# A change to a kernel

A Trainium2 kernel in raw Bass for eight cores. Each change is traced through the code before it is run; then its result is given, and at the end why.

## The inputs

From the reference program:

~~~python
D_MODEL = 1024
BATCH = 8
SEQ = 4096
DEPTH = 2
N_MIXERS = 2
D_FF = 2816
CONV_WIDTH = 31
ATTN_GROUPS = ((128, 1), (512, 4), (2048, 16))
N_GROUPS = len(ATTN_GROUPS)
HEADS_PER_GROUP = 8
HEAD_DIM = 128
QKV_COLS = N_GROUPS * 3 * HEADS_PER_GROUP * HEAD_DIM
ATTN_OUT = HEADS_PER_GROUP * HEAD_DIM
ATTN_BLOCK = 128
NORM_EPS = 1e-6
N_CONV_LAYERS = (DEPTH + N_MIXERS - 1) // N_MIXERS
N_ATTN_LAYERS = DEPTH // N_MIXERS
kernel_name = "hybrid_conformer_conv_dilated_attn_macaron"
def setup_inputs(seed: int = 0) -> dict:
    key = jax.random.key(seed)
    ks = jax.random.split(key, 16)
    nrm = lambda k, shape, scale: jax.random.normal(k, shape, jnp.float32) * scale
    return {
        "x": nrm(ks[0], (BATCH, SEQ, D_MODEL), 1.0),
        "norm_g": 1.0 + nrm(ks[1], (DEPTH, 3, D_MODEL), 0.02),
        "ffn_w_in": nrm(ks[2], (DEPTH, 2, D_MODEL, 2 * D_FF), D_MODEL ** -0.5),
        "ffn_w_out": nrm(ks[3], (DEPTH, 2, D_FF, D_MODEL), D_FF ** -0.5),
        "conv_w_pw1": nrm(ks[4], (N_CONV_LAYERS, D_MODEL, 2 * D_MODEL), D_MODEL ** -0.5),
        "conv_b_pw1": nrm(ks[5], (N_CONV_LAYERS, 2 * D_MODEL), 0.01),
        "conv_w_dw": nrm(ks[6], (N_CONV_LAYERS, CONV_WIDTH, D_MODEL), CONV_WIDTH ** -0.5),
        "conv_b_dw": nrm(ks[7], (N_CONV_LAYERS, D_MODEL), 0.01),
        "conv_norm_g": 1.0 + nrm(ks[8], (N_CONV_LAYERS, D_MODEL), 0.02),
        "conv_w_pw2": nrm(ks[9], (N_CONV_LAYERS, D_MODEL, D_MODEL), D_MODEL ** -0.5),
        "conv_b_pw2": nrm(ks[10], (N_CONV_LAYERS, D_MODEL), 0.01),
        "attn_w_qkv": nrm(ks[11], (N_ATTN_LAYERS, D_MODEL, QKV_COLS), D_MODEL ** -0.5),
        "attn_q_norm": 1.0 + nrm(ks[12], (N_ATTN_LAYERS, N_GROUPS, HEAD_DIM), 0.02),
        "attn_k_norm": 1.0 + nrm(ks[13], (N_ATTN_LAYERS, N_GROUPS, HEAD_DIM), 0.02),
        "attn_w_o": nrm(ks[14], (N_ATTN_LAYERS, ATTN_OUT, D_MODEL), ATTN_OUT ** -0.5),
    }
~~~

## The kernel

This version passes the check below. Parts that the changes do not touch are left out, as marked.

~~~python
import collections
import contextlib
import numpy as np
import concourse.bass as bass
import concourse.mybir as mybir
from concourse.bass_utils import run_bass_kernel_spmd
F32 = mybir.dt.float32
BF16 = mybir.dt.bfloat16
AF = mybir.ActivationFunctionType
ALU = mybir.AluOpType
P = 128
D = 1024
DC = 8
FF = 2816
FC = 22
T = 512
NHEAD = 8
DIL = (1, 4, 16)
EPS = 1e-6
CW = 31
NEG = -30000.0
# ... lines 22 to 28 stand in the diff
STQ = "act"
class Res:
    __slots__ = ("w", "r")
# ... lines 32 to 34 left out
def mkres(n):
    return [Res() for _ in range(n)]
# ... lines 37 to 40 left out
class Prog:
    ENG = ("pe", "act", "dve", "pool", "sp")
    def __init__(self, nc):
        self.nc = nc
        self.sem = {e: nc.alloc_semaphore(name="cs_" + e) for e in self.ENG if e != "sp"}
# ... lines 46 to 54 left out
    def op(self, eng, fn, reads=(), writes=(), inc=True, chan=None, chain=False):
# ... lines 56 to 75 left out
        for k, (s, v) in evs.items():
            if eng != "sp" and s is self.sem[eng]:
# ... lines 78 to 82 left out
            waits.append((s, v))
# ... lines 84 to 95 left out
        self.q[eng].append((waits, fn, incs))
# ... lines 97 to 105 left out
    def barrier(self):
        evs = []
        for e in self.ENG:
            if e != "sp" and self.cnt[e] > 0:
                evs.append((self.sem[e], self.cnt[e]))
        for c in self.chans:
            if c.n > 0:
                evs.append((c.sem, c.n * 16))
        for e in self.ENG:
            waits = []
            for s, v in evs:
                if e != "sp" and s is self.sem[e]:
# ... lines 118 to 121 left out
                waits.append((s, v))
            self.q[e].append((waits, None, None))
# ... lines 124 to 143 left out
class Bank:
    def __init__(self, t):
        self.t = t
        self.res = Res()
class WStream:
    def __init__(self, K, kind, slots, plan):
        self.K = K
        self.kind = kind
        self.slots = slots
        self.sres = mkres(len(slots))
# ... lines 154 to 164 left out
    def acquire(self):
        k = self.pos
        self.pos += 1
        assert k < self.released + len(self.slots)
        self.K.wforce(self, k)
        n = len(self.slots)
        return self.slots[k % n], self.sres[k % n]
    def release(self):
        self.released += 1
# ... lines 174 to 178 left out
    def issue(self):
        K = self.K
        pg = K.pg
# ... lines 182 to 184 left out
        idx = self.plan[k]
        slot, sres, ch = self.slots[s], self.sres[s], self.chs[s]
        conv = K.convA if self.kind == "A" else K.convB
        scr = K.wA if self.kind == "A" else K.wB
        scr_res = K.wA_res if self.kind == "A" else K.wB_res
        nel = 2048 if self.kind == "A" else K.srcB(idx)[1] * 128
        if idx in conv:
# ... lines 192 to 202 left out
        st = K.load_part(self.kind, idx, k0, k1)
        def finish(age0=len(K.loads)):
            K.cast_part(slot[:, k0 * w:k1 * w], st, (k1 - k0) * w, sres)
            if last:
# ... lines 207 to 213 stand in the diff
            conv.add(idx)
            self.part = 0
            self.filled += 1
        else:
            self.part += 1
class Kern:
# ... lines 220 to 226 stand in the diff
        self.stage_i = 0
        self.conv_i = 0
        self.cst_i = 0
        self.loads = collections.deque()
        self.bg = collections.deque()
        self.bg2 = collections.deque()
# ... lines 233 to 239 stand in the diff
        self.build()
    def srcA(self, idx):
        if idx < 88:
            li, j = divmod(idx, 22)
# ... lines 244 to 247 left out
        if idx < 120:
            g, hh = divmod(idx - 96, 8)
            return self.d_qkv, g * 3072 + hh * 128, g * 3072 + 1024 + hh * 128
        g, pr = divmod(idx - 120, 4)
# ... lines 252 to 266 left out
    def load_part(self, kind, idx, k0, k1):
        pg = self.pg
        s = self.stage_i % NST
        self.stage_i += 1
        st, stres, ch = self.stageF[s], self.stage_res[s], self.stage_ch[s]
        if kind == "A":
            src, ca, cb = self.srcA(idx)
            sv = src.rearrange("(a p) c -> p a c", p=P)
# ... lines 275 to 282 left out
        else:
            src, kc, c0 = self.srcB(idx)
            sv = src.rearrange("(a p) c -> p a c", p=P)
            stv = st[:, 0:(k1 - k0) * 128].rearrange("p (a c) -> p a c", c=128)
            pg.op("sp", lambda e: e.dma_start(out=stv, in_=sv[:, k0:k1, c0:c0 + 128]), writes=[stres], chan=ch)
        return s
# ... lines 289 to 300 stand in the diff
            return act
        if oth.wants():
            return oth
        return act if act.wants() else None
    def blocked(self, ws):
# ... lines 306 to 312 stand in the diff
        while True:
            ws = self.pick()
            if ws is None or self.blocked(ws):
# ... lines 316 to 318 left out
        while k not in ws.done:
# ... lines 320 to 325 left out
    def preconv(self):
# ... lines 327 to 333 left out
        for kind, idx in items:
            conv = self.convA if kind == "A" else self.convB
            scr = self.wA[idx] if kind == "A" else self.wB[idx]
            sres = self.wA_res[idx] if kind == "A" else self.wB_res[idx]
# ... lines 338 to 340 left out
            for k0 in range(0, kc, pn):
# ... lines 342 to 353 left out
                st, stres = self.stageF[s], self.stage_res[s]
# ... lines 355 to 373 left out
    def tick(self, n=1):
        self.wpump()
        self.pump(n)
        self.pump2()
    def drain(self, tag=None):
# ... lines 379 to 387 stand in the diff
        nc, pg, S, NT = self.nc, self.pg, self.S, self.NT
        op = pg.op
        self.d_x = self.dram_in("x", [S, D])
# ... lines 391 to 403 left out
        self.d_out = nc.dram_tensor("out", [S, D], F32, kind="ExternalOutput").ap()
        wA = nc.dram_tensor("wA", [NA, P, 2048], BF16).ap()
        wB = nc.dram_tensor("wB", [NB, P, FF], BF16).ap()
# ... lines 407 to 412 left out
        self.qk_s = nc.dram_tensor("qk_s", [3, 2, NHEAD, P, S], BF16).ap()
        self.v_s = nc.dram_tensor("v_s", [3, S, D], BF16).ap()
# ... lines 415 to 417 left out
        self.dgs_res = mkres(16)
        up_d = nc.dram_tensor("up_d", [2, DC, P, 512], BF16).ap()
        hs_d = nc.dram_tensor("hs_d", [2, DC, P, 512], BF16).ap()
        self.up_d = [[up_d[s][c] for c in range(DC)] for s in range(2)]
        self.hs_d = [[hs_d[s][c] for c in range(DC)] for s in range(2)]
        self.up_res = [mkres(DC) for _ in range(2)]
        self.hs_res = [mkres(DC) for _ in range(2)]
        self.att_res = Res()
# ... lines 426 to 433 stand in the diff
            self.vcol = sb("vcol", [P, DC, NVR], F32)
            self.g32 = sb("g32", [P, DC, 6], F32)
            self.cbias = sb("cbias", [P, 32], F32)
            self.cgain = sb("cgain", [P, 32], F32)
            self.qkcol = sb("qkcol", [P, 6], F32)
            self.epsc = sb("epsc", [P, 2], F32)
# ... lines 440 to 442 left out
            with contextlib.ExitStack() as es:
# ... lines 444 to 470 left out
                op("dve", lambda e, b=b: e.tensor_copy(out=self.qkcol[:, :], in_=b.t[:, 0:6]),
                   reads=[b.res], writes=[self.c_res])
                op("dve", lambda e: e.tensor_scalar(out=self.g32[:, :, 0:6], in0=self.vcol[:, :, 0:6], scalar1=float(np.sqrt(D)),
                                                    scalar2=None, op0=ALU.mult), reads=[self.c_res], writes=[self.c_res])
                pg.barrier()
# ... lines 476 to 497 stand in the diff
                        self.bg2.append(self.preconv())
                    self.ffn_pair(0, 1)
# ... lines 500 to 503 left out
                self.drain()
                while self.bg2:
                    self.pump2()
                self.flush_stores(0)
                pg.barrier()
# ... lines 509 to 520 stand in the diff
                self.ch_xin = [pg.chan(f"xin3_{i}") for i in range(3)]
                self.aot = [self.sbp(f"aot{i}", [P, NHEAD, T], BF16) for i in range(2)]
                self.aot_res = mkres(2)
                self.ch_ao = [pg.chan(f"aoin{i}") for i in range(2)]
                planA, planB = [], []
# ... lines 526 to 538 left out
                for i in range(NT):
                    if i + 1 < NT:
                        self.wo(i + 1)
                    if i + 2 < NT:
                        self.bg.append((("load", i + 2), self.load_a_bg(i + 2)))
                    self.ffn3(i % 3, i % 2)
                    self.bg.append((("out", i), self.store_out(i % 3, i)))
                self.drain()
# ... lines 547 to 553 stand in the diff
        self.xT = [sbp(f"xT{i}", [P, DC, T], F32) for i in range(ns)]
        self.xT_res = [mkres(DC) for _ in range(ns)]
        self.sq = [sbp(f"sq{i}", [P, T], F32) for i in range(2)]
        self.sq_res = mkres(2)
        self.sq_i = 0
        self.acc = [sbp(f"acc{i}", [P, T], F32) for i in range(2)]
        self.acc_res = mkres(2)
        self.accb = [sbp(f"accb{i}", [P, T], BF16) for i in range(2)]
# ... lines 562 to 569 stand in the diff
        self.Gflat = [sbp(f"G{i}", [P, FC * T], BF16) for i in range(ng)]
        self.G = [g[:, :].rearrange("p (j t) -> p j t", t=T) for g in self.Gflat]
        self.cvf = [g[:, 0:16 * T].bitcast(F32).rearrange("p (c t) -> p c t", t=T) for g in self.Gflat]
        self.G_res = [mkres(FC) for _ in range(ng)]
        self.sg = [sbp(f"sg{i}", [P, T], F32) for i in range(2)]
        self.sg_res = mkres(2)
        self.sg_i = 0
    def alloc_phase1(self):
        sbp, pg = self.sbp, self.pg
# ... lines 579 to 581 left out
        NU = 32 * UW
        flat = sbp("cbuf", [P, 2 * NU + 4 * 2304], BF16)
        self.up = [flat[:, s * NU:(s + 1) * NU].rearrange("p (g m) -> p g m", m=UW) for s in range(2)]
        self.up_res_sb = [mkres(DC) for _ in range(2)]
        self.ctabw = flat[:, NU:NU + 2304].bitcast(F32)
        self.cpat = flat[:, NU + 2304:NU + 2368].bitcast(F32)
        self.ctab_res = Res()
        self.dg = [flat[:, 2 * NU + k * 2304:2 * NU + (k + 1) * 2304] for k in range(4)]
        self.dg_res = mkres(4)
# ... lines 591 to 605 stand in the diff
        self.vst_ch = [pg.chan(f"vst{i}") for i in range(4)]
        self.vst_i = 0
        self.ust = [sbp(f"ust{i}", [P, T], BF16) for i in range(4)]
        self.ust_res = mkres(4)
        self.ust_ch = [pg.chan(f"ust{i}") for i in range(4)]
        self.ust_i = 0
        self.up_ch = [[pg.chan(f"up{s}_{i}") for i in range(2)] for s in range(2)]
        self.hp_ch = [[pg.chan(f"hp{s}_{i}") for i in range(2)] for s in range(2)]
        self.hr_ch = [[pg.chan(f"hr{s}_{i}") for i in range(2)] for s in range(2)]
        self.halo = sbp("halo", [P, 32, 8], BF16)
        self.halo_res = Res()
# ... lines 617 to 620 left out
    def build_dg(self):
        op = self.pg.op
        op("sp", lambda e: e.dma_start(out=self.ctabw, in_=self.d_ctab[:, 0:1152]), writes=[self.ctab_res], chan=self.ch_ctab)
        op("sp", lambda e: e.dma_start(out=self.cpat, in_=self.d_ctab[:, 1216:1248]), writes=[self.ctab_res], chan=self.ch_ctab)
# ... lines 625 to 633 stand in the diff
            op(STQ, lambda e, k=k, c=c: e.dma_start(out=self.dg_s[c], in_=self.dg[k]),
               reads=[self.dg_res[k]], writes=[self.dgs_res[c]], chan=self.dg_ch[k])
            yield
    def load_dg(self):
        k = self.dg_i % 4
# ... lines 639 to 645 stand in the diff
        gres = self.G_res[s]
        op("sp", lambda e: e.dma_start(out=xtm, in_=self.d_x[i * T:(i + 1) * T, :].rearrange("(p b) d -> p b d", b=4)),
# ... lines 648 to 650 left out
        for dc in range(DC):
            b = self.bank()
            for tb in range(4):
                op("pe", lambda e, b=b, dc=dc, tb=tb: e.transpose(out=b.t[:, tb * 128:(tb + 1) * 128],
                                                                  in_=xtm[:, tb, dc * 128:(dc + 1) * 128],
                                                                  identity=self.ident_f[:, :]),
                   reads=gres, writes=[b.res], inc=(tb == 3))
            op("dve", lambda e, b=b, dc=dc: e.tensor_copy(out=self.xT[s][:, dc, :], in_=b.t[:, :]),
               reads=[b.res], writes=[self.xT_res[s][dc]])
# ... lines 660 to 668 stand in the diff
                   reads=self.xT_res[s], writes=[self.xs_res[i]], chan=self.ch_xs[s])
    def store_out(self, s, i):
        op = self.pg.op
        for tb in range(4):
# ... lines 673 to 687 left out
            dst = self.d_out[i * T:(i + 1) * T, :].rearrange("(p b) d -> b p d", b=4)[tb]
# ... lines 689 to 696 left out
    def stat_chunk(self, a, src, src_res, dc):
# ... lines 698 to 705 left out
        dst, dres = (self.accb[a], self.accb_res[a]) if dc == DC - 1 else (acc, self.acc_res[a])
        op("pool", lambda e: e.tensor_tensor(out=dst[:, :], in0=acc[:, :], in1=sq[:, :], op=ALU.add),
           reads=[self.acc_res[a], self.sq_res[k]], writes=[dres])
    def stat_close(self, a, lead=1, poly=False):
# ... lines 710 to 716 stand in the diff
                op("pe", lambda e, q=q: e.matmul(b.t[:, 0:128], self.blk_b[:, :], self.accb[a][:, q * 128:(q + 1) * 128],
                                                 start=(q == 0), stop=(q == 3)),
                   reads=[self.accb_res[a], self.c_res], writes=[b.res], inc=(q == 3))
# ... lines 720 to 725 left out
        dst, dres = self.rstd[k], self.rstd_res[k]
        op("act", lambda e: e.activation(out=dst[:, 0:n], in_=b.t[:, 0:n], func=AF.Ln, bias=self.epsc[:, 0:1]),
           reads=[b.res, self.c_res], writes=[dres])
# ... lines 729 to 743 stand in the diff
        for dc in range(DC):
            op("pe", lambda e, dc=dc: e.matmul(b.t[:, :], sv[:, dc, half * 128:(half + 1) * 128], h[:, dc, :],
                                               start=(dc == 0), stop=(dc == DC - 1)),
               reads=[sres, h_res[dc]], writes=[b.res], inc=(dc == DC - 1))
    def order(self, n, lead):
        seq = [(0, k) for k in range(lead)]
        for k in range(n):
            seq.append((1, k))
            if k + lead < n:
                seq.append((0, k + lead))
        return seq
    def ffn_in(self, gs, h, h_res, slot, sres, j):
        op = self.pg.op
        sv = slot[:, :].rearrange("p (a c) -> p a c", c=256)
        bg, bu = self.bank(), self.bank()
# ... lines 759 to 766 left out
    def ffn_out(self, gs, s, slot, sres, dc):
        op = self.pg.op
        xT, xres = self.xT[s], self.xT_res[s]
        sv = slot[:, :].rearrange("p (a c) -> p a c", c=128)
# ... lines 771 to 777 left out
    def ffn_pair(self, li, gnext):
        held = {}
        self.active = "A"
        for s, j in self.order(FC, 3):
            if j == 0:
                self.drain(("norm", s))
# ... lines 784 to 789 left out
        self.active = "B"
        st = [None, None]
        for s, dc in self.order(DC, 2):
# ... lines 793 to 803 left out
    def ffn3(self, s, hs):
        self.drain(("norm", s))
        self.active = "A"
        for j in range(FC):
            slot, sres = self.wsA.acquire()
# ... lines 809 to 811 left out
        self.active = "B"
        for dc in range(DC):
            slot, sres = self.wsB.acquire()
# ... lines 815 to 817 left out
    def pw1(self, s, c, slot, sres):
        op = self.pg.op
        h, h_res = self.h[s], self.h_res[s]
        sv = slot[:, :].rearrange("p (a c) -> p a c", c=256)
        ba, bgt = self.bank(), self.bank()
        self.mm8(bgt, sv, 1, h, h_res, sres)
        self.mm8(ba, sv, 0, h, h_res, sres)
        k = self.sg_i % 2
        self.sg_i += 1
        op("act", lambda e: e.activation(out=self.sg[k][:, :], in_=bgt.t[:, :], func=AF.Sigmoid, bias=self.vcol[:, c, 7:8]),
           reads=[bgt.res, self.c_res], writes=[self.sg_res[k]])
        ui = self.ust_i % 4
        self.ust_i += 1
        ust = self.ust[ui]
# ... lines 832 to 853 stand in the diff
        up, ur = self.up[s], self.up_res_sb[s][c]
        b = self.bank()
        for q in range(4):
            hc = 2 * c + q // 2
            dg = self.dg[hc % 4].rearrange("p (q l c) -> p q l c", q=2, l=LAG)
# ... lines 859 to 863 left out
        cres = [self.G_res[s][2 * c], self.G_res[s][2 * c + 1]]
        cv = self.cvf[s][:, c, :]
        op("dve", lambda e: e.tensor_tensor(out=cv.rearrange("p (q m) -> p q m", q=4), in0=b.t[:, :].rearrange("p (q m) -> p q m", q=4),
# ... lines 867 to 872 stand in the diff
        held = {}
        for _ in range(4):
            self.load_dg()
        st = []
        late = collections.deque()
        def conv(c):
# ... lines 879 to 886 left out
            self.tick()
        for s, c in self.order(DC, 3):
            if c == 0:
# ... lines 890 to 898 stand in the diff
            self.tick()
            if s == 1 and c >= 1:
                conv(c - 1)
        while late:
            late.popleft()()
        conv(DC - 1)
# ... lines 905 to 919 stand in the diff
        op = self.pg.op
# ... lines 921 to 944 stand in the diff
        xT, xres = self.xT[s], self.xT_res[s]
        a = self.new_stat()
        for dc in range(DC):
            slot, sres = self.wsB.acquire()
            sv = slot[:, 0:DC * 128].rearrange("p (a c) -> p a c", c=128)
# ... lines 950 to 956 left out
            self.tick()
        self.bg.append((("norm", s), self.norm_h(a, s, s, 2, 2 if s == 0 else 1)))
    def qk_unit(self, s, i, g, hh, slot, sres):
# ... lines 960 to 1023 stand in the diff
        def rows(dc, tb):
            hd = h[:, dc, :]
            if g < 2:
                return hd[:, tb * 128:(tb + 1) * 128]
            return hd.rearrange("x (n b) -> x b n", b=4)[:, tb]
        for t2 in range(2):
            b = self.bank()
            for q in range(2):
                tb = t2 * 2 + q
                for dc in range(DC):
                    op("pe", lambda e, b=b, dc=dc, tb=tb, q=q: e.matmul(
                        b.t[:, q * 256:(q + 1) * 256], rows(dc, tb), sv[:, dc, :],
                        start=(dc == 0), stop=(dc == DC - 1)),
                       reads=[sres, h_res[dc]], writes=[b.res], inc=(dc == DC - 1 and q == 1))
            outv = self.vst[k][:, t2 * 2:t2 * 2 + 2, :]
            inv = b.t[:, :].rearrange("p (q c) -> p q c", c=256)
            op("dve", lambda e, outv=outv, inv=inv: e.tensor_copy(out=outv, in_=inv), reads=[b.res], writes=[self.vst_res[k]])
        c0 = pr * 256
        def store():
# ... lines 1043 to 1065 stand in the diff
            if s == 0:
                held[k] = self.wsA.acquire()
            kind, g, u = units[k]
# ... lines 1069 to 1085 stand in the diff
        op = self.pg.op
        s, k = i % 3, i % 2
        op("sp", lambda e: e.dma_start(out=self.xT[s][:, :, :].rearrange("p a t -> p (a t)"), in_=self.xs[i]),
# ... lines 1089 to 1095 left out
    def wo(self, i):
        op = self.pg.op
        s, k = i % 3, i % 2
        self.drain(("load", i))
        self.active = "B"
        xT, xres = self.xT[s], self.xT_res[s]
        a = self.new_stat()
        for dc in range(DC):
            slot, sres = self.wsB.acquire()
            sv = slot[:, 0:DC * 128].rearrange("p (a c) -> p a c", c=128)
# ... lines 1106 to 1116 left out
    def attention(self):
        nc, pg, S = self.nc, self.pg, self.S
        op = pg.op
        sbp = self.sbp
# ... lines 1121 to 1131 left out
        NBUF = 3
# ... lines 1133 to 1150 left out
        def loads(it):
            hh, g = iters[it]
# ... lines 1153 to 1193 left out
        for hh in range(NHEAD):
            oacc, lacc = oaccs[hh % 2], laccs[hh % 2]
            oacc_res, lacc_res = oacc_ress[hh % 2], lacc_ress[hh % 2]
            for g in range(3):
# ... lines 1198 to 1219 left out
                def pv(r, n0):
# ... lines 1221 to 1252 left out
                    ov = accum(oacc, g, r, n0, nn)
# ... lines 1254 to 1266 left out
                units = [(r, n0) for r in range(d) for n0 in range(0, nb, 4)]
# ... lines 1268 to 1291 left out
    prev = np.where(j >= i, 0.0, NEG)
    mask = np.concatenate([cur, prev], axis=1).astype(np.float32)
    return ident, mask
# ... lines 1295 to 1301 stand in the diff
                lag = 4 * l + s - p
                if 0 <= lag < CW:
                    tab[:, :, l, s] = w_dw[CW - 1 - lag].reshape(32, 32).T
        cst[rows, 0:1152] = tab.reshape(32, 1152)
# ... lines 1306 to 1312 stand in the diff
    ident, mask = host_consts()
    vrow = np.concatenate([
        f(inputs["norm_g"]).reshape(6, D),
# ... lines 1316 to 1343 left out
    res = run_bass_kernel_spmd(k.nc, maps, core_ids=list(range(8)))
    out = np.stack([np.asarray(r["out"], dtype=np.float32) for r in res.results], axis=0)
    return out
~~~

## The check

Each version is built for the chip and then run in the instruction-level simulator with its race detector on. The run must end, and the outputs must be finite and agree with the reference within bounds. A version can fail by a data race, a semaphore race, a deadlock, NaN or inf, wrong values, a read of memory that it has not written, or a refusal by the build. The simulator fills memory that was never written with NaN and refuses most reads of bytes that still belong to an earlier tile. The race detector takes semaphore waits and drains, with what follows from them, as order. Queue order serves between TensorE's matmuls and transposes, except in the row-tile case below; on another engine it does not order a compute instruction's write after an earlier compute instruction's read, whatever the distance. It also counts as data races, when nothing orders them, two engines on one PSUM bank and 32-partition quadrant, reads included; two matmuls from different row tiles of one tiling mode into one bank and quadrant; and two Pool instructions in which different Q7 cores both read or both write the same 16 partitions, the cores being counted from each operand's start partition. A wait on an engine's compute instruction covers its earlier compute instructions. Most reads of SBUF or PSUM bytes last written under another tensor's name are refused, padding included.

## Change 1, to the kernel above

~~~diff
--- before.py
+++ after.py
@@ -22,7 +22,8 @@
 NVR = 11
 LAG = 9
 UW = 136
-NST = 4
+NST = 5
+NDEF = 6
 NA = 132
 NB = 48
 SAME_ENGINE_SYNC = True
@@ -207,7 +208,7 @@
                 self.done.add(k)
                 K.flush_stores(1)
                 c = K.next_cst()
-                K.pending_stores.append(lambda: pg.op(STQ, lambda e: e.dma_start(out=scr[idx][:, 0:nel], in_=slot[:, 0:nel]),
+                K.pending_stores.append(lambda: pg.op("sp", lambda e: e.dma_start(out=scr[idx][:, 0:nel], in_=slot[:, 0:nel]),
                                                       reads=[sres], writes=[scr_res[idx]], chan=c))
         K.loads.append([0, finish])
         if last:
@@ -220,7 +221,7 @@
     def __init__(self, S=4096):
         self.S = S
         self.NT = S // T
-        self.nc = bass.Bass("TRN2", target_bir_lowering=False)
+        self.nc = bass.Bass("TRN2", target_bir_lowering=False, dynamic_dma_scratch_size=1024)
         self.pg = Prog(self.nc)
         self.convA = set()
         self.convB = set()
@@ -233,7 +234,7 @@
         self.pending_stores = []
         self.qstores = []
         self.pend = None
-        self.pend_b = None
+        self.defer = collections.deque()
         self.qk_i = 0
         self.active = "A"
         self.pre = {}
@@ -289,12 +290,7 @@
     def cast_part(self, out, s, n, sres):
         pg = self.pg
         st, stres = self.stageF[s], self.stage_res[s]
-        ce = ("dve", "act", "dve", "pool", "act")[self.conv_i % 5]
-        self.conv_i += 1
-        if ce == "act":
-            pg.op("act", lambda e: e.activation(out=out, in_=st[:, 0:n], func=AF.Identity), reads=[stres], writes=[sres])
-        else:
-            pg.op(ce, lambda e: e.tensor_copy(out=out, in_=st[:, 0:n]), reads=[stres], writes=[sres])
+        pg.op("pool", lambda e: e.tensor_copy(out=out, in_=st[:, 0:n]), reads=[stres], writes=[sres])
     def pick(self):
         act, oth = (self.wsA, self.wsB) if self.active == "A" else (self.wsB, self.wsA)
         if act.wants() and (act.margin() < 3 or not oth.wants() or act.part > 0):
@@ -306,7 +302,7 @@
         conv = self.convA if ws.kind == "A" else self.convB
         return ws.plan[ws.filled] not in conv and len(self.loads) >= NST
     def wpump(self):
-        while self.loads and self.loads[0][0] >= 3:
+        while self.loads and self.loads[0][0] >= 2:
             self.loads.popleft()[1]()
         for l in self.loads:
             l[0] += 1
@@ -379,9 +375,12 @@
         while self.bg and (tag is None or any(t == tag for t, _ in self.bg)):
             self.pump(1)
     def bank(self):
-        b = self.banks[self.bank_i % 8]
+        b = self.banks[self.bank_i % self.ring]
         self.bank_i += 1
         return b
+    def sbank(self):
+        self.sb_i += 1
+        return self.banks[6 + self.sb_i % 2]
     def dram_in(self, name, shape, dt=F32):
         return self.nc.dram_tensor(name, list(shape), dt, kind="ExternalInput").ap()
     def build(self):
@@ -426,8 +425,11 @@
         self.ao_res = Res()
         with contextlib.ExitStack() as top:
             sb = lambda name, shape, dt: top.enter_context(nc.sbuf_tensor(name, list(shape), dt))
-            self.banks = [Bank(top.enter_context(nc.psum_tensor(f"bank{i}", [P, 512], F32))) for i in range(8)]
+            self.ps = top.enter_context(nc.psum_tensor("bank", [P, 4096], F32))
+            self.banks = [Bank(self.ps[:, i * 512:(i + 1) * 512]) for i in range(8)]
             self.bank_i = 0
+            self.sb_i = 0
+            self.ring = 6
             self.ident_f = sb("ident_f", [P, P], F32)
             self.ones_b = sb("ones_b", [P, P], BF16)
             self.blk_b = sb("blk_b", [P, P], BF16)
@@ -476,22 +478,25 @@
                 pg.emit()
             with contextlib.ExitStack() as es:
                 self.sbp = lambda name, shape, dt: es.enter_context(nc.sbuf_tensor("p1_" + name, list(shape), dt))
-                self.alloc_common(2, 2)
+                self.alloc_common(2, 2, 3)
                 self.alloc_phase1()
                 planA, planB = [], []
-                for _ in range(NT // 2):
+                for p in range(NT // 2):
                     planA += list(range(0, 22)) + list(range(88, 96))
+                    if p > 0:
+                        planA += list(range(132 - NDEF, 132))
                     planB += list(range(0, 8)) + 2 * list(range(32, 40))
                     planA += list(range(22, 44)) + list(range(44, 66))
                     planB += list(range(8, 16)) + list(range(16, 24))
                     planA += list(range(96, 132))
+                planA += list(range(132 - NDEF, 132))
                 self.wsA = WStream(self, "A", self.slotsA, planA)
                 self.wsB = WStream(self, "B", self.slotsB, planB)
                 self.wpump()
                 self.bg.append((("load", 0), self.load_x(0, 0)))
-                self.bg.append((("norm", 0), self.norm_x(0)))
+                self.bg.append((("norm", 0), self.norm_x(0, 0)))
                 self.bg.append((("load", 1), self.load_x(1, 1)))
-                self.bg.append((("norm", 1), self.norm_x(1)))
+                self.bg.append((("norm", 1), self.norm_x(1, 1)))
                 self.bg2.append(self.build_dg())
                 for i in range(0, NT, 2):
                     if i == 2:
@@ -509,12 +514,15 @@
                 pg.emit()
             with contextlib.ExitStack() as es:
                 self.sbp = lambda name, shape, dt: es.enter_context(nc.sbuf_tensor("p2_" + name, list(shape), dt))
+                self.ring = 8
                 self.attention()
+                self.ring = 6
+                self.bank_i = 0
                 pg.barrier()
                 pg.emit()
             with contextlib.ExitStack() as es:
                 self.sbp = lambda name, shape, dt: es.enter_context(nc.sbuf_tensor("p3_" + name, list(shape), dt))
-                self.alloc_common(3, 1)
+                self.alloc_common(3, 1, 2)
                 self.otm = self.sbp("otm", [P, 4, D], F32)
                 self.otm_res = mkres(4)
                 self.ch_out = [pg.chan(f"xout3_{i}") for i in range(4)]
@@ -547,7 +555,7 @@
                 self.flush_stores(0)
                 pg.barrier()
                 pg.emit()
-    def alloc_common(self, ns, ng):
+    def alloc_common(self, ns, ng, nh):
         sbp, pg = self.sbp, self.pg
         self.slotsA = [sbp(f"slotA{i}", [P, 2048], BF16) for i in range(6)]
         self.slotsB = [sbp(f"slotB{i}", [P, FF], BF16) for i in range(3)]
@@ -562,8 +570,11 @@
         self.accb_res = mkres(2)
         self.acc_i = 0
         self.acc_open = [False, False]
-        self.h = [sbp(f"h{i}", [P, DC, T], BF16) for i in range(2)]
-        self.h_res = [mkres(DC) for _ in range(2)]
+        self.hbuf = [sbp(f"h{i}", [P, DC, T], BF16) for i in range(nh)]
+        self.hbuf_res = [mkres(DC) for _ in range(nh)]
+        self.h = self.hbuf[0:2]
+        self.h_res = self.hbuf_res[0:2]
+        self.hsel = (0, 1, nh - 1)
         self.rstd = [sbp(f"rstd{i}", [P, T], F32) for i in range(2)]
         self.rstd_res = mkres(2)
         self.rstd_i = 0
@@ -591,15 +602,14 @@
         self.dg_ch = [pg.chan(f"dg{i}") for i in range(4)]
         self.dg_i = 0
         q0 = 2 * NU
-        self.r2 = [flat[:, q0 + i * 1024:q0 + (i + 1) * 1024].bitcast(F32) for i in range(3)]
-        self.r2_res = mkres(3)
-        q0 += 3072
+        self.r2 = [flat[:, q0 + i * 2048:q0 + (i + 1) * 2048].bitcast(F32) for i in range(2)]
+        self.r2_res = mkres(2)
+        q0 += 4096
         self.vst = [flat[:, q0 + i * 1024:q0 + (i + 1) * 1024].rearrange("p (b d) -> p b d", d=256) for i in range(4)]
         self.vst_res = mkres(4)
-        q0 += 4096
-        self.sqh = [flat[:, q0 + i * 512:q0 + (i + 1) * 512] for i in range(3)]
-        self.sqh_res = mkres(3)
-        self.qst = [flat[:, i * 512:(i + 1) * 512] for i in range(3)]
+        self.sqh = [flat[:, i * 1024:(i + 1) * 1024] for i in range(2)]
+        self.sqh_res = mkres(2)
+        self.qst = [flat[:, 2048 + i * 1024:2048 + (i + 1) * 1024] for i in range(3)]
         self.qst_res = mkres(3)
         self.qst_ch = [pg.chan(f"qst{i}") for i in range(3)]
         self.qst_i = 0
@@ -625,9 +635,9 @@
         yield
         for c in range(16):
             k = c % 4
-            op("pool", lambda e, k=k, c=c: e.tensor_tensor(out=self.dg[k].rearrange("p (a b) -> p a b", b=32),
-                                                           in0=self.cpat.unsqueeze(1).to_broadcast([P, 72, 32]),
-                                                           in1=self.ctabw[:, c * 72:(c + 1) * 72].unsqueeze(2).to_broadcast([P, 72, 32]),
+            op("pool", lambda e, k=k, c=c: e.tensor_tensor(out=self.dg[k].rearrange("p (a b s) -> p a b s", b=32, s=4),
+                                                           in0=self.cpat.unsqueeze(1).unsqueeze(3).to_broadcast([P, 18, 32, 4]),
+                                                           in1=self.ctabw[:, c * 72:(c + 1) * 72].rearrange("p (l s) -> p l s", s=4).unsqueeze(2).to_broadcast([P, 18, 32, 4]),
                                                            op=ALU.mult),
                reads=[self.ctab_res], writes=[self.dg_res[k]])
             yield
@@ -639,7 +649,7 @@
         c = self.dg_i % 16
         self.dg_i += 1
         self.pg.op("sp", lambda e: e.dma_start(out=self.dg[k], in_=self.dg_s[c]),
-                   reads=[self.dgs_res[c]], writes=[self.dg_res[k]] + self.r2_res + self.vst_res + self.sqh_res, chan=self.dg_ch[k])
+                   reads=[self.dgs_res[c]], writes=[self.dg_res[k]] + self.r2_res + self.vst_res, chan=self.dg_ch[k])
     def load_x(self, s, i):
         op = self.pg.op
         xtm = self.x_tm[s]
@@ -660,9 +670,9 @@
             self.stat_chunk(a, self.xT[s][:, dc, :], [self.xT_res[s][dc]], dc)
             yield
         self.pre[s] = yield from self.stat_close(a)
-    def norm_x(self, s):
+    def norm_x(self, s, hb):
         rstd, rres = self.pre[s]
-        self.scale_h(s, s, 0, rstd, rres)
+        self.scale_h(s, self.hbuf[hb], self.hbuf_res[hb], 0, rstd, rres)
         yield
     def store_xs(self, s, i):
         self.pg.op(STQ, lambda e: e.dma_start(out=self.xs[i], in_=self.xT[s][:, :, :].rearrange("p a t -> p (a t)")),
@@ -710,7 +720,7 @@
         op = self.pg.op
         for _ in range(lead):
             yield
-        b = self.bank()
+        b = self.sbank()
         n = 128 if poly else T
         if poly:
             for q in range(4):
@@ -729,15 +739,15 @@
         op("act", lambda e: e.activation(out=dst[:, 0:n], in_=dst[:, 0:n], func=AF.Exp, scale=-0.5),
            reads=[dres], writes=[dres])
         return dst, dres
-    def scale_h(self, s, hs, gi, rstd, rres):
+    def scale_h(self, s, h, h_res, gi, rstd, rres):
         for dc in range(DC):
-            self.pg.op("dve", lambda e, dc=dc: e.scalar_tensor_tensor(out=self.h[hs][:, dc, :], in0=self.xT[s][:, dc, :],
+            self.pg.op("dve", lambda e, dc=dc: e.scalar_tensor_tensor(out=h[:, dc, :], in0=self.xT[s][:, dc, :],
                                                                       scalar=self.g32[:, dc, gi:gi + 1], in1=rstd[:, :],
                                                                       op0=ALU.mult, op1=ALU.mult),
-                       reads=[self.xT_res[s][dc], rres, self.c_res], writes=[self.h_res[hs][dc]])
+                       reads=[self.xT_res[s][dc], rres, self.c_res], writes=[h_res[dc]])
     def norm_h(self, a, s, hs, gi, lead=1):
         rstd, rres = yield from self.stat_close(a, lead)
-        self.scale_h(s, hs, gi, rstd, rres)
+        self.scale_h(s, self.h[hs], self.h_res[hs], gi, rstd, rres)
         yield
     def mm8(self, b, sv, half, h, h_res, sres):
         op = self.pg.op
@@ -832,22 +842,22 @@
         op("dve", lambda e: e.scalar_tensor_tensor(out=ust[:, :], in0=ba.t[:, :], scalar=self.vcol[:, c, 6:7],
                                                    in1=self.sg[k][:, :], op0=ALU.add, op1=ALU.mult),
            reads=[ba.res, self.sg_res[k], self.c_res], writes=[self.ust_res[ui]])
-        dst = self.up_d[s][c].rearrange("(p k) (q m) -> q k p m", p=4, q=4)
-        for q in range(4):
-            op("sp", lambda e, q=q: e.dma_start(out=dst[q], in_=ust[32 * q:32 * q + 32, :].rearrange("k (p m) -> k p m", p=4)),
-               reads=[self.ust_res[ui]], writes=[self.up_res[s][c]], chan=self.ust_ch[ui], chain=(q > 0))
+        def write():
+            op(STQ, lambda e: e.dma_start(out=self.up_d[s][c], in_=ust[:, :]),
+               reads=[self.ust_res[ui]], writes=[self.up_res[s][c]], chan=self.ust_ch[ui])
+        return write
     def up_read(self, s, c):
         op = self.pg.op
         up = self.up[s]
-        w = [self.up_res_sb[s][c]] + (self.qst_res if s == 0 else [self.ctab_res])
-        src, sr = (self.halo, self.halo_res) if s == 0 else (None, self.up_res_sb[0][c])
+        w = [self.up_res_sb[s][c], self.ctab_res] + self.qst_res + self.sqh_res
         if s == 0:
             op("pool", lambda e: e.tensor_copy(out=up[:, 4 * c:4 * c + 4, 0:8], in_=self.halo[:, 4 * c:4 * c + 4, :]),
                reads=[self.halo_res], writes=w)
         else:
             op("pool", lambda e: e.tensor_copy(out=up[:, 4 * c:4 * c + 4, 0:8], in_=self.up[0][:, 4 * c:4 * c + 4, 128:136]),
                reads=[self.up_res_sb[0][c]], writes=w)
-        op("sp", lambda e: e.dma_start(out=up[:, 4 * c:4 * c + 4, 8:136], in_=self.up_d[s][c].rearrange("p (q m) -> p q m", q=4)),
+        src = self.up_d[s][c].rearrange("(q k) (p m) -> (k p) q m", q=4, p=4)
+        op(STQ, lambda e: e.dma_start(out=up[:, 4 * c:4 * c + 4, 8:136], in_=src),
            reads=[self.up_res[s][c]], writes=w, chan=self.up_ch[s][c % 2])
     def conv_chunk(self, s, c, a):
         op = self.pg.op
@@ -867,6 +877,9 @@
                                             in1=self.cbias[:, 4 * c:4 * c + 4].unsqueeze(2).to_broadcast([P, 4, 128]), op=ALU.add),
            reads=[b.res, self.c_res], writes=cres)
         self.stat_chunk(a, cv, cres, c)
+        op("pool", lambda e: e.tensor_tensor(out=cv.rearrange("p (q m) -> p q m", q=4), in0=cv.rearrange("p (q m) -> p q m", q=4),
+                                             in1=self.cgain[:, 4 * c:4 * c + 4].unsqueeze(2).to_broadcast([P, 4, 128]), op=ALU.mult),
+           reads=cres + [self.c_res], writes=cres)
     def conv_pair(self):
         op = self.pg.op
         self.active = "A"
@@ -890,9 +903,10 @@
                 self.drain(("norm", s))
             if s == 0:
                 held[c] = self.wsA.acquire()
-            self.pw1(s, c, held[c][0], held[c][1])
-            while late:
+            w = self.pw1(s, c, held[c][0], held[c][1])
+            while len(late) > 1:
                 late.popleft()()
+            late.append(w)
             late.append(lambda s=s, c=c: self.up_read(s, c))
             if s == 1:
                 self.wsA.release()
@@ -905,15 +919,18 @@
         op("pool", lambda e: e.tensor_copy(out=self.halo[:, :, :], in_=self.up[1][:, :, 128:136]),
            reads=self.up_res_sb[1], writes=[self.halo_res])
         self.drain()
-        gens = []
-        for s in range(2):
-            gens.append(self.conv_norm(st[s], s))
+        gens = [self.conv_norm(st[s], s) for s in range(2)]
         for g in gens:
             next(g)
-        self.active = "B"
+        self.active = "A" if self.defer else "B"
         for s in range(2):
             for _ in gens[s]:
                 pass
+            for _ in range(3):
+                if self.defer:
+                    self.defer.popleft()()
+                    self.tick()
+        self.active = "B"
         for s in range(2):
             self.conv_out(s)
     def conv_norm(self, a, s):
@@ -921,24 +938,26 @@
         rstd, rres = yield from self.stat_close(a, 0, True)
         yield
         cvf, up = self.cvf[s], self.up[s]
-        reads = collections.deque()
+        late = collections.deque()
         for c in range(DC):
             cres = [self.G_res[s][2 * c], self.G_res[s][2 * c + 1]]
-            for q in range(4):
-                gq = 4 * c + q
-                op("dve", lambda e, c=c, q=q, gq=gq: e.scalar_tensor_tensor(
-                    out=cvf[:, c, q * 128:(q + 1) * 128], in0=cvf[:, c, q * 128:(q + 1) * 128], scalar=self.cgain[:, gq:gq + 1],
-                    in1=rstd[:, 0:128], op0=ALU.mult, op1=ALU.mult),
-                   reads=cres + [rres, self.c_res], writes=cres)
-            op("act", lambda e, c=c: e.activation(out=up[:, 4 * c:4 * c + 4, 8:136],
-                                                  in_=cvf[:, c, :].rearrange("p (q m) -> p q m", q=4), func=AF.Silu),
+            cv = cvf[:, c, :].rearrange("p (q m) -> p q m", q=4)
+            op("dve", lambda e, cv=cv: e.tensor_tensor(out=cv, in0=cv, in1=rstd[:, 0:128].unsqueeze(1).to_broadcast([P, 4, 128]),
+                                                       op=ALU.mult),
+               reads=cres + [rres], writes=cres)
+            op("act", lambda e, c=c, cv=cv: e.activation(out=up[:, 4 * c:4 * c + 4, 8:136], in_=cv, func=AF.Silu),
                reads=cres, writes=[self.up_res_sb[s][c]])
-            dst = self.hs_d[s][c].rearrange("(q k) (p m) -> p k q m", q=4, p=4)
-            for p in range(4):
-                op(STQ, lambda e, c=c, p=p, dst=dst: e.dma_start(out=dst[p], in_=up[32 * p:32 * p + 32, 4 * c:4 * c + 4, 8:136]),
-                   reads=[self.up_res_sb[s][c]], writes=[self.hs_res[s][c]], chan=self.hp_ch[s][c % 2], chain=(p > 0))
-            op("sp", lambda e, c=c: e.dma_start(out=self.h[s][:, c, :], in_=self.hs_d[s][c]),
-               reads=[self.hs_res[s][c]], writes=[self.h_res[s][c]], chan=self.hr_ch[s][c % 2])
+            while late:
+                late.popleft()()
+            def move(c=c):
+                dst = self.hs_d[s][c].rearrange("(q k) (p m) -> (k p) q m", q=4, p=4)
+                op(STQ, lambda e: e.dma_start(out=dst, in_=up[:, 4 * c:4 * c + 4, 8:136]),
+                   reads=[self.up_res_sb[s][c]], writes=[self.hs_res[s][c]], chan=self.hp_ch[s][c % 2])
+                op("sp", lambda e: e.dma_start(out=self.h[s][:, c, :], in_=self.hs_d[s][c]),
+                   reads=[self.hs_res[s][c]], writes=[self.h_res[s][c]], chan=self.hr_ch[s][c % 2])
+            late.append(move)
+        while late:
+            late.popleft()()
     def conv_out(self, s):
         op = self.pg.op
         h, h_res = self.h[s], self.h_res[s]
@@ -960,64 +979,59 @@
         op = self.pg.op
         h, h_res = self.h[s], self.h_res[s]
         sv = slot[:, :].rearrange("p (a c) -> p a c", c=256)
-        for which in range(2):
-            b1 = self.bank()
-            self.mm8(b1, sv, which, h, h_res, sres)
-            k = self.qk_i % 3
-            self.qk_i += 1
-            op("act", lambda e, k=k, b=b1: e.activation(out=self.sqh[k], in_=b.t[:, :], func=AF.Square),
-               reads=[b1.res], writes=[self.sqh_res[k]])
-            if self.pend is not None:
-                self.pend()
-                self.pend = None
-            def tail(k=k, b1=b1, which=which):
-                b2 = self.bank()
-                op("pe", lambda e: e.matmul(b2.t[:, :], self.ones_b[:, :], self.sqh[k], start=True, stop=True),
-                   reads=[self.sqh_res[k], self.c_res], writes=[b2.res])
-                r2, r2r = self.r2[k], self.r2_res[k]
-                op("act", lambda e: e.activation(out=r2, in_=b2.t[:, :], func=AF.Ln, bias=self.epsc[:, 1:2]),
-                   reads=[b2.res, self.c_res], writes=[r2r])
-                def stage_b():
-                    op("act", lambda e: e.activation(out=r2, in_=r2, func=AF.Exp, scale=-0.5),
-                       reads=[r2r], writes=[r2r])
-                    qi = self.qst_i % 3
-                    self.qst_i += 1
-                    col = which * 3 + g
-                    if g == 2:
-                        ov = self.qst[qi].rearrange("x (b n) -> x n b", b=4)
-                        iv = b1.t[:, :].rearrange("x (n b) -> x n b", b=4)
-                        rv = r2.rearrange("x (n b) -> x n b", b=4)
-                    elif g == 0:
-                        ov = self.qst[qi].rearrange("x (m p) -> x p m", p=4)
-                        iv = b1.t[:, :].rearrange("x (p m) -> x p m", p=4)
-                        rv = r2.rearrange("x (p m) -> x p m", p=4)
-                    else:
-                        ov, iv, rv = self.qst[qi], b1.t[:, :], r2
-                    op("dve", lambda e: e.scalar_tensor_tensor(out=ov, in0=iv, scalar=self.qkcol[:, col:col + 1], in1=rv,
-                                                               op0=ALU.mult, op1=ALU.mult),
-                       reads=[b1.res, r2r, self.c_res], writes=[self.qst_res[qi]])
-                    while self.qstores:
-                        self.qstores.pop(0)()
-                    self.qstores.append(lambda: op(
-                        STQ, lambda e: e.dma_start(out=self.qk_s[g, which, hh, :, i * T:(i + 1) * T], in_=self.qst[qi]),
-                        reads=[self.qst_res[qi]], chan=self.qst_ch[qi]))
-                prevb = self.pend_b
-                self.pend_b = stage_b
-                if prevb is not None:
-                    prevb()
-            self.pend = tail
+        self.bank_i += self.bank_i % 2
+        bi = self.bank_i % self.ring
+        bq, bk = self.bank(), self.bank()
+        both = self.ps[:, bi * 512:(bi + 2) * 512]
+        self.mm8(bq, sv, 0, h, h_res, sres)
+        if self.pend is not None:
+            self.pend()
+            self.pend = None
+        self.mm8(bk, sv, 1, h, h_res, sres)
+        k = self.qk_i % 2
+        self.qk_i += 1
+        sqh, sqr = self.sqh[k], self.sqh_res[k]
+        r2, r2r = self.r2[k], self.r2_res[k]
+        op("act", lambda e: e.activation(out=sqh, in_=both, func=AF.Square), reads=[bq.res, bk.res], writes=[sqr])
+        def tail():
+            o0, o1 = self.banks[6], self.banks[7]
+            for w, o in ((0, o0), (1, o1)):
+                op("pe", lambda e, w=w, o=o: e.matmul(o.t[:, :], self.ones_b[:, :], sqh[:, w * T:(w + 1) * T], start=True, stop=True),
+                   reads=[sqr, self.c_res], writes=[o.res], inc=(w == 1))
+            op("act", lambda e: e.activation(out=r2, in_=self.ps[:, 3072:4096], func=AF.Ln, bias=self.epsc[:, 1:2]),
+               reads=[o0.res, o1.res, self.c_res], writes=[r2r])
+            op("act", lambda e: e.activation(out=r2, in_=r2, func=AF.Exp, scale=-0.5), reads=[r2r], writes=[r2r])
+            qi = self.qst_i % 3
+            self.qst_i += 1
+            for w, b in ((0, bq), (1, bk)):
+                col = w * 3 + g
+                ov, iv, rv = self.qst[qi][:, w * T:(w + 1) * T], b.t[:, :], r2[:, w * T:(w + 1) * T]
+                if g == 2:
+                    ov = ov.rearrange("x (b n) -> x n b", b=4)
+                    iv = iv.rearrange("x (n b) -> x n b", b=4)
+                    rv = rv.rearrange("x (n b) -> x n b", b=4)
+                elif g == 0:
+                    ov = ov.rearrange("x (m p) -> x p m", p=4)
+                    iv = iv.rearrange("x (p m) -> x p m", p=4)
+                    rv = rv.rearrange("x (p m) -> x p m", p=4)
+                op("dve", lambda e, ov=ov, iv=iv, rv=rv, col=col: e.scalar_tensor_tensor(
+                    out=ov, in0=iv, scalar=self.qkcol[:, col:col + 1], in1=rv, op0=ALU.mult, op1=ALU.mult),
+                   reads=[b.res, r2r, self.c_res], writes=[self.qst_res[qi]])
+            dst = self.qk_s[g, :, hh, :, i * T:(i + 1) * T].rearrange("w e t -> e w t")
+            self.put_store(lambda: op(
+                "sp", lambda e: e.dma_start(out=dst, in_=self.qst[qi].rearrange("e (w t) -> e w t", w=2)),
+                reads=[self.qst_res[qi]], chan=self.qst_ch[qi]))
+        self.pend = tail
+    def put_store(self, f):
+        while self.qstores:
+            self.qstores.pop(0)()
+        self.qstores.append(f)
     def qk_flush(self):
         if self.pend is not None:
             self.pend()
             self.pend = None
-        if self.pend_b is not None:
-            self.pend_b()
-            self.pend_b = None
-        while self.qstores:
-            self.qstores.pop(0)()
-    def v_unit(self, s, i, g, pr, slot, sres):
-        op = self.pg.op
-        h, h_res = self.h[s], self.h_res[s]
+    def v_unit(self, h, h_res, i, g, pr, slot, sres):
+        op = self.pg.op
         sv = slot[:, :].rearrange("p (a c) -> p a c", c=256)
         k = self.vst_i % 4
         self.vst_i += 1
@@ -1043,23 +1057,24 @@
             if g == 2:
                 for p in range(4):
                     dst = self.v_s[2].rearrange("(b p i a) c -> p i a b c", b=4, p=4, i=self.NT)[p][i][:, :, c0:c0 + 256]
-                    op(STQ, lambda e, p=p, dst=dst: e.dma_start(out=dst, in_=self.vst[k][32 * p:32 * p + 32, :, :]),
+                    op("sp", lambda e, p=p, dst=dst: e.dma_start(out=dst, in_=self.vst[k][32 * p:32 * p + 32, :, :]),
                        reads=[self.vst_res[k]], chan=self.vst_ch[k], chain=(p > 0))
                 return
             if g == 0:
                 dst = self.v_s[0, i * T:(i + 1) * T, c0:c0 + 256].rearrange("(m p) c -> m p c", p=4)
             else:
                 dst = self.v_s[1].rearrange("(p i m) c -> i m p c", p=4, i=self.NT)[i][:, :, c0:c0 + 256]
-            op(STQ, lambda e: e.dma_start(out=dst, in_=self.vst[k]), reads=[self.vst_res[k]], chan=self.vst_ch[k])
-        while self.qstores:
-            self.qstores.pop(0)()
-        self.qstores.append(store)
+            op("sp", lambda e: e.dma_start(out=dst, in_=self.vst[k]), reads=[self.vst_res[k]], chan=self.vst_ch[k])
+        self.put_store(store)
     def qkv_pair(self, i):
         self.active = "A"
         held = {}
         units = [(0, g, hh) for g in range(3) for hh in range(NHEAD)] + [(1, g, pr) for g in range(3) for pr in range(4)]
         nxt = i + 2 < self.NT
-        for s, k in self.order(len(units), 3):
+        n = len(units)
+        seq = [(s, k) for s, k in self.order(n, 3) if not (s == 1 and k >= n - NDEF)]
+        ha, hb, hc = self.hsel
+        for s, k in seq:
             if k == 0:
                 self.drain(("norm", s))
                 self.store_xs(s, i + s)
@@ -1069,17 +1084,31 @@
             if kind == 0:
                 self.qk_unit(s, i + s, g, u, held[k][0], held[k][1])
             else:
-                if self.pend is not None or self.pend_b is not None:
-                    self.qk_flush()
-                self.v_unit(s, i + s, g, u, held[k][0], held[k][1])
-            if s == 1:
+                self.qk_flush()
+                self.v_unit(self.h[s], self.h_res[s], i + s, g, u, held[k][0], held[k][1])
+            if s == 1 or k >= n - NDEF:
                 self.wsA.release()
             if kind == 1 and u == 0 and g == 0 and nxt:
                 self.bg.append((("load", s), self.load_x(s, i + 2 + s)))
-            if k == len(units) - 1 and nxt:
-                self.drain(("load", s))
-                self.bg.append((("norm", s), self.norm_x(s)))
+                if s == 1:
+                    self.bg.append((("norm", 0), self.norm_x(0, hc)))
             self.tick(1 if kind == 1 else 0)
+        if nxt:
+            self.drain()
+            self.bg.append((("norm", 1), self.norm_x(1, ha)))
+        def late(g, u, h=self.h[1], h_res=self.h_res[1]):
+            slot, sres = self.wsA.acquire()
+            self.v_unit(h, h_res, i + 1, g, u, slot, sres)
+            self.wsA.release()
+        for kind, g, u in units[n - NDEF:]:
+            self.defer.append(lambda g=g, u=u: late(g, u))
+        self.hsel = (hc, ha, hb)
+        self.h = [self.hbuf[hc], self.hbuf[ha]]
+        self.h_res = [self.hbuf_res[hc], self.hbuf_res[ha]]
+        if not nxt:
+            while self.defer:
+                self.defer.popleft()()
+                self.tick()
         while self.qstores:
             self.qstores.pop(0)()
     def load_a(self, i):
@@ -1295,7 +1324,7 @@
 def conv_table(w_dw, b_dw, norm_g):
     cst = np.zeros((P, 1376), np.float32)
     for p in range(4):
-        rows = slice(32 * p, 32 * p + 32)
+        rows = slice(p, P, 4)
         tab = np.zeros((32, 32, LAG, 4), np.float32)
         for l in range(LAG):
             for s in range(4):
@@ -1306,7 +1335,7 @@
         cst[rows, 1152:1184] = b_dw.reshape(32, 32).T
         cst[rows, 1184:1216] = norm_g.reshape(32, 32).T
         cst[rows, 1216:1248] = np.eye(32, dtype=np.float32)
-        cst[rows, 1248 + 32 * p:1280 + 32 * p] = 1.0
+        cst[rows, 1248 + p:1376:4] = 1.0
     return cst
 def make_in_maps(inputs, n_cores=8, S=4096):
     f = lambda a: np.ascontiguousarray(np.asarray(a, dtype=np.float32))
~~~

### Trace

1. Hunks, in order.
- `NST` 4→5, `NDEF = 6`.
- Weight scratch stores move from the ACT queue to SP; DMA scratch is set to 1024; `defer` replaces `pend_b`.
- Casts go to Pool only; the load age limit goes 3→2.
- `bank()` runs over `ring` (6). `sbank()` gives banks 6 and 7. One PSUM tensor `ps` is sliced into 8 banks.
- `planA` moves six V units of the second tile to the next pair; ring is 8 for attention.
- `alloc_common` takes `nh`: three h buffers, rotated by `hsel`.
- r2, vst, sqh and qst get new offsets in `flat`; the `dg` layout becomes (l, b, s).
- `load_dg` drops `sqh_res`; `norm_x` and `scale_h` take buffers.
- `up` writes become one DMA, and writes and reads come one unit later; cgain moves to Pool.
- `conv_pair` runs deferred units; `conv_norm` uses single DMAs.
- `qk_unit` handles q and k together. `v_unit` takes h, and its stores go to SP.
- `qkv_pair` filters its sequence, releases slots early and rotates h.
- The host tables interleave partitions.

2. Partition relabelling. `"(q k) (p m) -> (k p) q m"`: k steps 512 and p steps 128, and 4·128 = 512, so (k p) is one dim of step 128. Partition 4k+p matches `rows = slice(p, P, 4)` and `1248 + p:1376:4`. The dg output column is 4b+s, the same order, and `cpat` holds eye(32) on rows p, p+4, and so on. Values agree.

3. The cgain move. Statistics are taken from `cv` by `stat_chunk`, and the Pool multiply follows with `reads=cres`, `writes=cres`. DVE then multiplies by rstd alone. The product is the same, and the statistics still see the ungained value.

4. Overlays in `flat`. NU = 32·136 = 4352. sqh covers 0..2048 and qst 2048..5120, so `qst[2]` reaches into `up[1]` (from 4352) and into ctabw. `up_read` now lists `ctab_res`, `qst_res` and `sqh_res`. In the other direction, are reads of `up` finished before sqh is written? The Square waits for a PE matmul issued after `conv_out(1)`. Those matmuls waited for the `hr` loads, which waited for the stores out of `up`. The halo copy on Pool precedes the Pool statistics that the later norm needs. Closed.

5. vst and dg. r2 takes 4096 columns and vst 4096, so 8192 of 4·2304 = 9216. Deferred V units write vst after the conv matmuls. Their DVE copy waits for a later PE matmul, which covers the earlier ones, and `load_dg` writes `vst_res`, which orders the load before the copy. Closed.

6. PSUM. `self.bank_i += self.bank_i % 2` makes bi one of 0, 2, 4, so `both` is two adjacent banks. A tail is emitted within the next unit and its banks return two or three units later. Banks 6 and 7 are written and read by the tail without a break. The Trainium skill allows one instruction to read several PSUM banks on this chip, so `self.ps[:, 3072:4096]` is legal for ACT.

7. h rotation. In the first pair `hsel = (0, 1, 2)`. norm(0) goes to buffer 2 and norm(1) to buffer 0 after the loop; `late` captures buffer 1 through its default arguments before `self.h` is replaced. Buffer 1 is next written as hc of the following pair, after that pair's `conv_pair` has run the deferred units. The rstd slots of load 0 and load 1 are distinct. Sound.

8. Weight slots in `qkv_pair`. The loop acquires at s = 0 through `held[k]` and releases under `if s == 1 or k >= n - NDEF`. n = 36, so the threshold is 30. `order(36, 3)` gives (0,0), (0,1), (0,2), (1,0), (0,3), and so on. Midway comes (1,14), (0,17). The end, filtered, is (1,27), (0,30), (1,28), (0,31), (1,29), (0,32), (0,33), (0,34), (0,35). Are releases still in the order of acquisition?

9. Counts, with B the stream position of unit 0. After (1,27), released = B+28. Unit (0,30) then releases: B+29. But `release` only does `self.released += 1`; it names no slot. The count now says that units 0 to 28 are free, while what is really free is 0 to 27 and 30. Unit 28's slot is still needed by (1,28), and unit 29's by (1,29).

10. Consequence. There are six A slots, `slots[k % n]`. `acquire` asserts `k < self.released + len(self.slots)`, so the window before (0,30) ends at B+33. After its release B+34 enters, and (B+34) % 6 = (B+28) % 6, unit 28's slot. The `self.tick()` that ends the (0,30) trip runs `wpump`, whose `while True:` issues until nothing is wanted or it is blocked. The body of `wants` is left out; the assert and the fixed slot count point to the same window.

11. Does the fill precede (1,28) in emission? In the first pair index 130 is unconverted: it goes through `load_part`, and the cast is emitted only at age 2, probably after (1,28). From the second pair on every such index is in `conv`, so `blocked` is false and `if idx in conv:` takes the short path from scratch (its body is left out). The write to the slot is then emitted before (1,28).

12. What (1,28) reads. `held[28]` still gives that slot. Its matmuls list `reads=[sres, ...]`, so they wait for the refill: no race, but the weights are those of unit 34. Unit 28 is group 1, pair 0; unit 34 is group 2, pair 2. Then (1,28) releases to B+30, B+35 refills unit 29's slot, and (1,29) reads unit 35's weights. By (0,35) the count reaches B+36, so the assert never fires and nothing hangs.

13. Size of the damage. For the second tile of each later pair, 512 columns of group 1's V (heads 0 to 3) come from other weights. The values are finite and of normal size, and they go through `v_s` into attention and the output.

14. Other places. `planA` agrees with the acquires: 36 per pair, six deferred after 88..95 when p > 0, and six at the end. The last deferred store stays in `qstores` until the next `put_store`, before vst reuse. The space total cannot be formed from the printed lines. Attention's use of `b.t` as a slice is left out.

15. Weighing. The order-breaking release follows from printed lines on every schedule, because it lies in emission order; every dependency is still tracked, so no race or deadlock should surface. Only the unseen `wants` could hold the refill back. Finite outputs outside the bounds are the forecast.

Verdict before the run: it gives wrong values (chance of passing: 9 in 100).

### Result

The version read memory that it had not written, or went out of bounds.

~~~text
RuntimeError: Attempt to read data for sbuf tensor p1_cbuf (id: 49) accessed memory that's uninitialized
~~~

## Trying a fix

The message names `p1_cbuf`, the tensor sliced as `flat`; it gives no offset. `while len(late) > 1` keeps one `up_read` back, so trip t has emitted reads only up to trip t-2. `order(DC, 3)` ends (0,7), (1,5), (1,6), (1,7), trips 12 to 15. Trip 14 calls `conv(5)`, which likely runs both tiles, but `up_read(1, 5)` of trip 13 is still queued; `conv(6)` has the same gap. Chunk 5 of `up[1]` is columns 7072 to 7616, beyond `cpat` (ends 6720) and `qst`, hence unwritten in the first pair. A repair must emit each read before its `conv`; emptying the queue on those two trips keeps the delay elsewhere. The order slip of steps 8 to 12, releases out of acquisition order, is mended too: the six s = 0 units move behind (1,29).

~~~diff
--- before.py
+++ after.py
@@ -905,5 +905,5 @@
                 held[c] = self.wsA.acquire()
             w = self.pw1(s, c, held[c][0], held[c][1])
-            while len(late) > 1:
+            while len(late) > (0 if s == 1 and c >= DC - 2 else 1):
                 late.popleft()()
             late.append(w)
@@ -1073,5 +1073,5 @@
         nxt = i + 2 < self.NT
         n = len(units)
-        seq = [(s, k) for s, k in self.order(n, 3) if not (s == 1 and k >= n - NDEF)]
+        seq = self.order(n - NDEF, 3) + [(0, k) for k in range(n - NDEF, n)]
         ha, hb, hc = self.hsel
         for s, k in seq:
~~~

For c up to 5 the entry before (1,c) is (0,c+2), so the delayed read of (1,c-1) is already out; for 6 and 7 the emptied queue supplies it. The new `seq` keeps 66 trips and the acquisition order of `planA`, and its releases run from unit 0 to 35. No buffer is added. The remaining risk is a fault hidden by the early stop, in the overlays, the two-bank reads or attention, since their left-out lines cannot be checked. A pass is more likely than not. Chance of passing: 70 in 100.

The patched version failed with a data race.

~~~text
RaceCondition: Single-core race (core 0)
WRITE(p1_h0) without proper synchronization with prior op READ(p1_h0) which is PE instruction #1974, but this WRITE is only synchronized with PE instructions through #1973. The current op is SDMA packets on HWDGE queue of SP (qSPDynamicHW) engines 0,1,2,3,4,5,6,7,8,9,10,11,12,13,14,15 (#247 on engine 0).
Prior Instruction I-2369 :  PE Matmult out=[dt.float32@bank_set+1536:[[4096, 128], [1, 512]]] in=[dt.bfloat16@p1_h0_set:[[4096, 128], [1, 512]], dt.bfloat16@p1_slotB2_set:[[2816, 128], [1, 128]]] start_tensor_calc=True stop_tensor_calc=False tile_size=(128, 128) tile_position=(0, 0) 
[cut]
~~~

### A second try, on top of the first

The uninitialised read of `p1_cbuf` is gone; a fault it hid now shows. A SP DMA writes `p1_h0`, ordered only after PE #1973, while PE #1974 reads it with `p1_slotB2`, as `conv_out` does; the message is cut. The writer is the load in `move`. `op` only queues its function, and `pg.emit()` likely calls it after all pairs. `out=self.h[s][:, c, :]` is looked up then, but `writes=[self.h_res[s][c]]` at once. `qkv_pair` now rebinds `self.h`; after one pair, or four, it is buffers 2 and 0, so the first pair's s = 1 load targets h0 while tracked as h1. The rebinding set it off. A repair must fix the buffer when the op is queued; a default argument does. Other printed queued functions use local or passed h.

~~~diff
--- before.py
+++ after.py
@@ -954,5 +954,5 @@
                 op(STQ, lambda e: e.dma_start(out=dst, in_=up[:, 4 * c:4 * c + 4, 8:136]),
                    reads=[self.up_res_sb[s][c]], writes=[self.hs_res[s][c]], chan=self.hp_ch[s][c % 2])
-                op("sp", lambda e: e.dma_start(out=self.h[s][:, c, :], in_=self.hs_d[s][c]),
+                op("sp", lambda e, h=self.h[s]: e.dma_start(out=h[:, c, :], in_=self.hs_d[s][c]),
                    reads=[self.hs_res[s][c]], writes=[self.h_res[s][c]], chan=self.hr_ch[s][c % 2])
             late.append(move)
~~~

The default argument takes the buffer while `conv_norm` runs, before the rotation, so the address and the tracked resource agree again in every pair, and `conv_out` reads what the load wrote. No count, buffer or space total changes. Left-out lines, such as those of `ffn_pair`, might also look up `self.h` inside a queued function, and attention and the overlays have not yet been reached. A pass remains more likely than not. Chance of passing: 77 in 100.

The patched version passed the check.

The pass confirms the buffer fixed when the load is queued, and the emptied queue; the patched version was not run on a chip. It cures both faults without extra waits. The two last tile-1 trips give up the added lag, and the last three tile-1 units no longer interleave with the six V units. The `seq` hunk was never run alone, so it is not proven. That `conv(5)` runs both tiles and when `pg.emit()` comes were guesses at left-out lines.

## Why change 1 failed

The check's rule decides the first fault: bytes must be written before they are read. Tracking cannot help, because no dependency makes a read wait for a write emitted later. Before the change `while late:` emptied the queue on every trip, so each `up_read` came out one trip after its `pw1` and before its conv. By the code a chip would convolve leftover data: harm (not run).

The second fault has its own rule, from the code: waits are made from `reads` and `writes` when `op` is called, so the address in the queued function has to name the same buffer. The check then wants a write ordered after an earlier read. Before the change `self.h` was not rebound within the phase, so a late lookup gave the same buffer. By the code a chip would load one buffer while `conv_out` reads another: harm (not run).

The trace in hindsight. No step ran the `late` queue. Step 1 says the writes and reads come "one unit later". That is so against the old code, but there the read already lagged its `pw1` by one trip, so it now lags by two, and the step did not follow this up. Step 4 checked `up_read` against the overlays only, not against its conv. Popping the queue by hand over the last trips of `order(DC, 3)` would have shown the gap.

Step 7's "Sound" is also false, as the second run shows. It followed the captures in `late`, but not the `lambda e` in `conv_norm`, which `self.q[eng].append((waits, fn, incs))` stores with its lookup of `self.h[s]` still open.

The arithmetic of steps 8 to 12 on the slot releases recounts correctly. Its consequence was not run, since the first error came before it and the patched version removes that order. Step 15's "every dependency is still tracked" is false: the convs of chunks 5 and 6 take no dependency on the `up_read` emitted after them, and the loads in `conv_norm` can be tracked under another h buffer than the one they write.

To carry over. When a change lengthens the lag of a queue of deferred operations, pop the queue by hand through the tail of the loop, where the interleaving stops, and check that each consumer is emitted after its producer. When it rebinds an attribute, look for stored functions that read it only when they are called.
